# A change to a kernel

A Trainium2 kernel in Tile. Each change is traced through the code before it is run; then its result is given, and at the end why.

## The reference

~~~python
import math
import jax, jax.numpy as jnp
from jax import lax
import numpy as np
D_MODEL = 1024
BATCH = 1
SEQ = 1024
DEPTH = 1
CHUNK = 64
D_MIX = D_MODEL
SB_HEADS = 8
SB_HEAD_DIM = 64
D_SB = SB_HEADS * SB_HEAD_DIM
CONV_GROUPS = 8
D_CONV = D_MIX - D_SB
CONV_WIDTH = 3
D_FF = 2816
Q_BLOCK = 128
EPS = 1e-6
D_IN = 3 * D_SB + 3 * D_CONV
kernel_name = "hybrid_stickbreaking_shortconv_macaron"
def rmsnorm(x, g):
    xf = x.astype(jnp.float32)
    y = xf * lax.rsqrt(jnp.mean(xf * xf, axis=-1, keepdims=True) + EPS)
    return (y * g.astype(jnp.float32)).astype(x.dtype)
def swiglu(h, w_gate, w_up, w_down):
    return (jax.nn.silu(h @ w_gate) * (h @ w_up)) @ w_down
def stick_breaking_attention(q, k, v):
    b, h, s, d = q.shape
    n_blk = s // Q_BLOCK
    scale = 1.0 / math.sqrt(d)
    kf = k.astype(jnp.float32)
    vf = v.astype(jnp.float32)
    key_pos = jnp.arange(s)
    q_blocks = q.reshape(b, h, n_blk, Q_BLOCK, d).transpose(2, 0, 1, 3, 4)
    def one_block(args):
        q_blk, blk = args
        z = jnp.einsum('bhqd,bhkd->bhqk', q_blk.astype(jnp.float32), kf) * scale
        q_pos = blk * Q_BLOCK + jnp.arange(Q_BLOCK)
        strict = key_pos[None, :] < q_pos[:, None]
        log_beta = jax.nn.log_sigmoid(z)
        log_keep = jnp.where(strict, log_beta - z, 0.0)
        later = lax.cumsum(log_keep, axis=3, reverse=True) - log_keep
        a = jnp.where(strict, jnp.exp(log_beta + later), 0.0)
        return jnp.einsum('bhqk,bhkd->bhqd', a, vf)
    out = lax.map(one_block, (q_blocks, jnp.arange(n_blk)))
    return out.transpose(1, 2, 0, 3, 4).reshape(b, h, s, d).astype(q.dtype)
def short_conv_mixer(gate_b, gate_c, u, conv_w, conv_b):
    s = u.shape[1]
    xc = gate_c * u
    pad = jnp.pad(xc, ((0, 0), (CONV_WIDTH - 1, 0), (0, 0)))
    y = conv_b
    for i in range(CONV_WIDTH):
        y = y + pad[:, i:i + s, :] * conv_w[i]
    return gate_b * y
def hybrid_mixer(h, w_in, conv_w, conv_b, sb_out_norm, conv_out_norm, w_out):
    b, s, _ = h.shape
    proj = h @ w_in
    q, k, v, gate_b, gate_c, u = jnp.split(
        proj, [D_SB, 2 * D_SB, 3 * D_SB, 3 * D_SB + D_CONV, 3 * D_SB + 2 * D_CONV], axis=-1)
    def heads(t):
        return t.reshape(b, s, SB_HEADS, SB_HEAD_DIM).transpose(0, 2, 1, 3)
    y_sb = stick_breaking_attention(heads(q), heads(k), heads(v))
    y_sb = y_sb.transpose(0, 2, 1, 3).reshape(b, s, D_SB)
    y_conv = short_conv_mixer(gate_b, gate_c, u, conv_w, conv_b)
    y = jnp.concatenate([rmsnorm(y_sb, sb_out_norm), rmsnorm(y_conv, conv_out_norm)], axis=-1)
    return y @ w_out
def setup_inputs(seed: int = 0) -> dict:
    key = jax.random.key(seed)
    ks = jax.random.split(key, 20)
    def w(k, shape, fan_in):
        return jax.random.normal(k, shape, jnp.float32) * fan_in ** -0.5
    def gain(k, shape):
        return 1.0 + 0.02 * jax.random.normal(k, shape, jnp.float32)
    return {
        "x": jax.random.normal(ks[0], (BATCH, SEQ, D_MODEL), jnp.float32),
        "ffn1_norm": gain(ks[1], (DEPTH, D_MODEL)),
        "ffn1_w_gate": w(ks[2], (DEPTH, D_MODEL, D_FF), D_MODEL),
        "ffn1_w_up": w(ks[3], (DEPTH, D_MODEL, D_FF), D_MODEL),
        "ffn1_w_down": w(ks[4], (DEPTH, D_FF, D_MODEL), D_FF),
        "mix_norm": gain(ks[5], (DEPTH, D_MODEL)),
        "w_in": w(ks[6], (DEPTH, D_MODEL, D_IN), D_MODEL),
        "conv_w": w(ks[7], (DEPTH, CONV_WIDTH, D_CONV), CONV_WIDTH),
        "conv_b": 0.01 * jax.random.normal(ks[8], (DEPTH, D_CONV), jnp.float32),
        "sb_out_norm": gain(ks[9], (DEPTH, D_SB)),
        "conv_out_norm": gain(ks[10], (DEPTH, D_CONV)),
        "w_out": w(ks[11], (DEPTH, D_MIX, D_MODEL), D_MIX),
        "ffn2_norm": gain(ks[12], (DEPTH, D_MODEL)),
        "ffn2_w_gate": w(ks[13], (DEPTH, D_MODEL, D_FF), D_MODEL),
        "ffn2_w_up": w(ks[14], (DEPTH, D_MODEL, D_FF), D_MODEL),
        "ffn2_w_down": w(ks[15], (DEPTH, D_FF, D_MODEL), D_FF),
        "final_norm": gain(ks[16], (D_MODEL,)),
    }
def reference(x, ffn1_norm, ffn1_w_gate, ffn1_w_up, ffn1_w_down, mix_norm, w_in, conv_w, conv_b,
              sb_out_norm, conv_out_norm, w_out, ffn2_norm, ffn2_w_gate, ffn2_w_up, ffn2_w_down,
              final_norm):
    for l in range(DEPTH):
        x = x + 0.5 * swiglu(rmsnorm(x, ffn1_norm[l]), ffn1_w_gate[l], ffn1_w_up[l], ffn1_w_down[l])
        x = x + hybrid_mixer(rmsnorm(x, mix_norm[l]), w_in[l], conv_w[l], conv_b[l],
                             sb_out_norm[l], conv_out_norm[l], w_out[l])
        x = x + 0.5 * swiglu(rmsnorm(x, ffn2_norm[l]), ffn2_w_gate[l], ffn2_w_up[l], ffn2_w_down[l])
    return rmsnorm(x, final_norm)
_drawn_inputs = setup_inputs
def setup_inputs(seed=0):
    import zlib
    import numpy as np
    out = dict(_drawn_inputs(seed))
    spreads = {}
    factors = {'ffn1_norm': 5.002,
     'conv_b': 8.0,
     'sb_out_norm': 5.739,
     'conv_out_norm': 5.721,
     'ffn2_norm': 8.0,
     'final_norm': 2.855}
    for name, (base, spread) in spreads.items():
        noise = np.random.default_rng([zlib.crc32(name.encode()), seed]).standard_normal(out[name].shape)
        drawn = base * np.exp(spread * noise) if base else spread * noise
        out[name] = __import__('jax').numpy.asarray(drawn.astype(out[name].dtype))
    for name, factor in factors.items():
        out[name] = (out[name] * factor).astype(out[name].dtype)
    return out
~~~

## The kernel

This version passes the check below. Parts that the changes do not touch are left out, as marked.

~~~python
import heapq
import math
from contextlib import ExitStack
import concourse.bass as bass
import concourse.tile as tile
from concourse import mybir
from concourse.masks import make_identity
from concourse._compat import with_exitstack
F32 = mybir.dt.float32
F32R = mybir.dt.float32r
AF = mybir.ActivationFunctionType
ALU = mybir.AluOpType
PSUM = bass.MemoryType.PSUM
DRAM = bass.MemoryType.DRAM
P = 128
S = 1024
D = 1024
DFF = 2816
HEADS = 8
HD = 64
DSB = HEADS * HD
DCONV = 512
HALF = 512
EPS = 1e-6
NEG = -1.0e30
EXP_CAP = 2.0**43
STAGES = ((0, 0), (1, 0), (10, 4), (3, 1), (6, 2), (8, 3), (7, 2), (4, 1), (2, 0), (11, 5), (9, 3), (5, 1))
FILL = (0.769, 0.666, 0.641, 0.799)
FIRST, AHEAD = 16, 3
STRETCH = 3
@with_exitstack
def hybrid_block(ctx: ExitStack, tc: tile.TileContext, t: dict):
    nc = tc.nc
    NK = D // P
    NF = DFF // P
    const = ctx.enter_context(tc.tile_pool(name="const", bufs=1))
    sb = ctx.enter_context(tc.tile_pool(name="sb", bufs=1))
    ps = ctx.enter_context(tc.tile_pool(name="ps", bufs=1, space=PSUM))
    dr = ctx.enter_context(tc.tile_pool(name="dr", bufs=1, space=DRAM))
    uid = [0]
    def nm(s):
        uid[0] += 1
        return f"{s}_{uid[0]}"
    def s(dt=F32):
        return sb.tile([P, HALF], dt, name=nm("s"), tag="s", bufs=72)
    def w4(dt=F32R):
        return sb.tile([P, S], dt, name=nm("w"), tag="w", bufs=10)
    def bank():
        return ps.tile([P, HALF], F32, name=nm("ps"), tag="ps", bufs=8)
    def small(shape=(P, 4), dt=F32):
        return sb.tile(list(shape), dt, name=nm("sm"), tag="sm", bufs=16)
    pending, clock, seq = [], [0], [0]
    def after(n, fn, *args):
        seq[0] += 1
        heapq.heappush(pending, (clock[0] + n, seq[0], fn, args))
    def next_event():
        _, _, fn, args = heapq.heappop(pending)
        fn(*args)
    def need(have, key):
        while key not in have:
            next_event()
        return have[key]
    def mm(out, lhs, rhs, **kw):
        nc.tensor.matmul(out, lhs, rhs, **kw)
        clock[0] += 1
        while pending and pending[0][0] <= clock[0]:
            next_event()
    last_silu, last_scaled = [None], [None]
    def behind(inst, earlier):
        tc.add_manual_dep(inst.ins, earlier.ins.name,
                          mybir.DependencyInfo(mybir.DependencyClass.NoSync, mybir.DependencyReason.DATA),
                          reason="order of the queue")
    def f(ap):
        return ap.bitcast(F32)
    def exact(name, fill):
        raw = s()[:, :P]
        fill(raw)
        out = const.tile([P, P], F32R, name=name)
        return out, nc.vector.tensor_copy(out, raw)
    ones_r, _ = exact("ones_r", lambda a: nc.vector.memset(a, 1.0))
    ident_r, ident_done = exact("ident_r", lambda a: make_identity(nc, a))
    ident, ones = f(ident_r), f(ones_r)
    mhalf = const.tile([P, 4], F32, name="mhalf")
    nc.vector.memset(mhalf, -0.5)
    def tri(name, fill_ge, fill_lt):
        raw = s()[:, :P]
        nc.gpsimd.memset(raw, fill_ge)
        nc.gpsimd.affine_select(
            out=raw, in_=raw, compare_op=ALU.is_ge, fill=fill_lt, base=0,
            pattern=[[-1, P]], channel_multiplier=1,
        )
        out = const.tile([P, P], F32R, name=name)
        nc.vector.tensor_copy(out, raw)
        return out
# ... lines 95 to 97 left out
    for name, n in rows:
        part = int(name != "ffn1_norm")
        gcol[name] = part, g0.get(part, 0)
        g0[part] = g0.get(part, 0) + n
    def gains_in(part):
        raw = s()[: g0[part], :P]
        for name, n in rows:
            src = t[name]
            src = src.rearrange("l i (k p) -> (l i k) p", p=P) if name == "conv_w" else src.rearrange(
                "l (k p) -> (l k) p", p=P)
            if gcol[name][0] == part:
                at = gcol[name][1]
                nc.sync.dma_start(out=raw[at : at + n, :], in_=src)
        return raw
    def gains_turn(part, raw):
        n = g0[part]
        gains[part] = const.tile([P, n], F32, name=f"gains{part}")
        gp = bank()
        nc.tensor.transpose(out=gp[:, :n], in_=raw, identity=ident[:n, :n])
        inst = nc.vector.tensor_copy(gains[part], gp[:, :n])
        behind(inst, ident_done)
        return inst
    def gain(name, k):
        part, c = gcol[name]
        return gains[part][:, c + k : c + k + 1]
    def split(hi, lo, x):
        nc.scalar.copy(hi, x)
        nc.vector.tensor_tensor(out=lo, in0=x, in1=f(hi), op=ALU.subtract)
        return hi, lo
    def scaled_split(hi, lo, x, scale):
        last_scaled[0] = nc.scalar.activation(hi, x, AF.Identity, scale=scale)
        nc.vector.scalar_tensor_tensor(out=lo, in0=x, scalar=scale, in1=f(hi), op0=ALU.mult, op1=ALU.subtract)
        return hi, lo
    class Loads:
        def __init__(self):
            self.specs, self.raw = None, []
        def load(self):
            spec = next(self.specs, None)
            if spec is None:
                return
            raw = sb.tile([P, 2 * S], F32, name=nm("raw"), tag="raw", bufs=2)
            for c0, n, view, src in spec:
                nc.sync.dma_start(out=view(raw[:, c0 : c0 + n]), in_=src)
            self.raw.append((raw, max(c0 + n for c0, n, _, _ in spec)))
        def take(self):
            return self.raw.pop(0)
    L = Loads()
    class Stream:
        def __init__(self):
            self.left, self.ready = 0, []
        def prepare(self):
            if self.ready or not self.left:
                return
            self.left -= 1
            raw = L.take()[0][:, :S]
            self.ready.append(split(w4(), w4(), raw))
            L.load()
        def __call__(self, ahead=6):
            self.prepare()
            if ahead is not None:
                after(ahead, self.prepare)
            return self.ready.pop(0)
    W = Stream()
    def mm3(out, lhs, rhs, start, stop, **kw):
        mm(out, lhs[0], rhs[0], start=start, stop=False, **kw)
        yield
        mm(out, lhs[0], rhs[1], start=False, stop=False, **kw)
        yield
        mm(out, lhs[1], rhs[0], start=False, stop=stop, **kw)
        yield
    def wk(w, k):
        return (w[0][:, k * P : (k + 1) * P], w[1][:, k * P : (k + 1) * P])
# ... lines 170 to 182 left out
    def run(gen):
        for _ in gen:
            pass
    def hs(hf):
        return slice(hf * HALF, (hf + 1) * HALF)
    class Rms:
        def __init__(self, ntiles, stretch=1):
            self.stretch = stretch
            self.n, self.left, self.acc, self.res, self.then = ntiles * P, ntiles, None, {}, None
        def add(self, x):
            if self.acc is None:
                self.acc = s()
                nc.scalar.activation(self.acc, x, AF.Square)
            else:
                sq = s()
                nc.scalar.activation(sq, x, AF.Square)
                nc.vector.tensor_tensor(out=self.acc, in0=self.acc, in1=sq, op=ALU.add)
            self.left -= 1
            if not self.left:
                after(10 * self.stretch, self.sums)
        def sums(self):
            st = bank()
            for j in range(4):
                nc.tensor.matmul(st[:, j : j + 1], self.acc[:, j * P : (j + 1) * P], ones[:, 0:1],
                                 start=True, stop=True)
            after(4 * self.stretch, self.columns, st)
        def columns(self, st):
            col = self.res["col"] = rsqrt_mean(st[:, 0:4], 4, self.n)
            after(8 * self.stretch, self.diagonals, col)
        def diagonals(self, col):
# ... lines 213 to 219 left out
            nc.vector.tensor_copy(ch, col)
            nc.vector.tensor_tensor(out=cl, in0=col, in1=f(ch), op=ALU.subtract)
            dh, dl = s(F32R), s(F32R)
            for j in range(4):
# ... lines 224 to 226 left out
            after(8 * self.stretch, self.broadcast, dh, dl)
        def broadcast(self, dh, dl=None):
            o = bank()
            if dl is None:
                nc.tensor.matmul(o, ones, dh, start=True, stop=True)
            else:
                nc.tensor.matmul(o, ones_r, dh, start=True, stop=False)
                nc.tensor.matmul(o, ones_r, dl, start=False, stop=True)
            after(4 * self.stretch, self.rows, o)
        def rows(self, o):
            row = s()
            nc.scalar.copy(row, o)
            self.res["row"] = row
            if self.then:
                self.then(row)
    def rsqrt_mean(sums, n, nfeat):
        v = small()[:, :n]
        nc.vector.tensor_scalar(out=v, in0=sums, scalar1=1.0 / nfeat, scalar2=EPS, op0=ALU.mult, op1=ALU.add)
        r = small()[:, :n]
        nc.gpsimd.tensor_tensor(out=r, in0=v, in1=mhalf[:, :n], op=ALU.pow)
        return r
    def normed(x, g, rms, hi, lo):
        y = s()
        nc.vector.scalar_tensor_tensor(out=y, in0=x, scalar=g, in1=rms, op0=ALU.mult, op1=ALU.mult)
        return split(hi, lo, y)
    class Norm:
        def __init__(self, gname):
            self.gname, self.a, self.x = gname, {}, {}
            self.st = [Rms(NK), Rms(NK)]
        def feed(self, k, hf, src, x, delay=10):
            self.x[k, hf] = x
            self.a[k, hf] = scaled_split(s(F32R), s(F32R), src, gain(self.gname, k))
            after(delay, self.st[hf].add, x)
        def __call__(self, k, hf):
            return self.a[k, hf]
        def col(self, hf):
            return need(self.st[hf].res, "col")
        def row(self, hf):
            return need(self.st[hf].res, "row")
        def rescale(self, k, hf):
            normed(self.x.pop((k, hf)), gain(self.gname, k), self.row(hf), *self.a[k, hf])
    x_tiles = {}
    def xT(d, hf):
        if (d, hf) not in x_tiles:
            x_tiles[d, hf] = s()
        return x_tiles[d, hf]
    w_in, w_out = t["w_in"][0], t["w_out"][0]
    QCOL, KCOL, VCOL, BCOL, CCOL, UCOL = (i * DSB for i in range(6))
    NQ = NF // 2
    FACTORS = ("P2", "P1", "P3", "P6", "P7", "P5", "Q4")
    c_sp = [dr.tile([7, NQ, P, HALF], F32, name=f"c_sp{i}") for i in range(2)]
    UPTO = (2, 3, 3, 3, 5, 6, 6, 6, 8, 9, 9, 9) + (NQ,) * 4
    MADE = (21, 22, 25, 35, 42, 43, 46, 56, 63, 64, 67) + (7 * NQ,) * 5
    TURNS = [(i % 4, UPTO[i - 4] if i > 3 else 0, n) for i, n in enumerate(UPTO)]
    def part(c0, src, **kw):
        n = src.shape[0] // P
        c = src.shape[1]
        return c0, n * c, (lambda a: a.rearrange("p (k c) -> p k c", c=c)), src.rearrange("(k p) c -> p k c", p=P)
    def ffn_weights(i, pre, nstd):
        wg, wu, wd = (t[f"{pre}_w_{n}"][0] for n in ("gate", "up", "down"))
        for m in range(int(i == 0), nstd):
            for w in (wg, wu):
                yield [part(0, w[:, m * P : (m + 1) * P])]
        for m in range(nstd, NF):
            yield [part(j * S, w[:, m * P : (m + 1) * P]) for j, w in enumerate((wg, wu))]
        for j, (g, q0, q1) in enumerate(TURNS):
            if i:
                continue
            n = (q1 - q0) * P
            rows = wd[2 * q0 * P : 2 * q1 * P].rearrange("(k two p) c -> two p k c", two=2, p=P)
            yield [(b * n, n, (lambda a: a.rearrange("p (k c) -> p k c", c=P)),
                    rows[two, :, :, d * P : (d + 1) * P])
                   for b, (two, d) in enumerate(((1, g), (0, g), (1, g + 4), (0, g + 4)))]
        for q in range(NQ * i):
            yield [part(0, wd[2 * q * P : 2 * (q + 1) * P])]
    def mixer_weights():
        def columns(c0):
            return [part(0, w_in[:, c0 : c0 + P])]
        def pairs(p):
            for c0 in (QCOL, KCOL):
                yield columns(c0 + p * P)
        def gates(i):
            for c0 in (CCOL, UCOL):
                yield columns(c0 + i * P)
        for _ in range(2):
            for k in VORDER:
                yield [part(j * DSB, w_in[kk * P : (kk + 1) * P, VCOL : VCOL + DSB]) for j, kk in enumerate(k)]
        yield from pairs(0)
        for i in range(2):
            yield from gates(i)
            yield columns(BCOL + i * P)
            yield from pairs(i + 1)
        yield from gates(2)
        yield from pairs(3)
        yield from gates(3)
        for i in (2, 3):
            yield columns(BCOL + i * P)
        for k0 in (4, 4, 0):
            for c in range(4):
                yield [part(0, w_out[k0 * P : (k0 + 4) * P, c * 2 * P : (c + 1) * 2 * P])]
    VORDER = ((0, 4), (1, 5), (2, 6), (3, 7))
    STD = (3, 3)
    N_MIXER = 8 + 8 + 12 + 12
    def all_weights():
        yield from ffn_weights(0, "ffn1", STD[0])
        yield from mixer_weights()
        yield from ffn_weights(1, "ffn2", STD[1])
    L.specs = all_weights()
    def gated(g, act):
        o = [s(), s()]
        for hf in range(2):
            rms = act.row(hf)
            nc.vector.tensor_tensor(out=o[hf], in0=rms, in1=g[hf], op=ALU.mult)
            nc.scalar.activation(o[hf], o[hf], AF.Silu)
            nc.vector.tensor_tensor(out=o[hf], in0=o[hf], in1=rms, op=ALU.mult)
        return o
    def left(raw, n=HALF, late="P7"):
        a = {}
        def blk(i, m=1):
            return raw[:, i * n : (i + m) * n]
        def pair(dt=F32R):
            return w4(dt)[:, : 2 * n]
        def halves(hi, lo, *names):
            for i, name in enumerate(names):
                a[name] = (hi[:, i * n : (i + 1) * n], lo[:, i * n : (i + 1) * n])
        def two(ap):
            return ap.rearrange("p (n c) -> p n c", c=n)
        yield a
        halves(*split(pair(), pair(), blk(0, 2)), "P2", "P1")
        yield
        y = pair(F32)
        nc.vector.tensor_tensor(out=two(y), in0=two(blk(1, 2)), in1=blk(3).unsqueeze(1).to_broadcast([P, 2, n]),
                                op=ALU.add)
        nc.vector.tensor_tensor(out=blk(3), in0=y[:, :n], in1=blk(2), op=ALU.add)
        nc.vector.tensor_tensor(out=blk(0), in0=blk(3), in1=blk(0), op=ALU.add)
        yield
        def wide():
            hi, lo = pair(), pair()
            split(two(hi), two(lo), two(raw[:, : 4 * n])[:, 0::3])
            halves(hi, lo, "P3", "P6")
        def narrow():
            halves(*split(pair(), pair(), y), "P7", "P5")
        for step in (wide, narrow) if late == "P7" else (narrow, wide):
            step()
            yield
        a["Q4"] = split(s(F32R)[:, :n], s(F32R)[:, :n], blk(2))
        L.load()
        yield
    def left_back(g, q0, q1):
        a = {}
        n = (q1 - q0) * P
        def load(to, i):
            nc.sync.dma_start(out=to.rearrange("p (k c) -> p k c", c=P),
                              in_=c_sp[1][i, q0:q1, :, g * P : (g + 1) * P].rearrange("k p c -> p k c"))
        def begin(i):
            raw = w4(F32)[:, : 2 * n]
            for j in range(2):
                load(raw[:, j * n : (j + 1) * n], i + j)
            return raw
        yield a
        raw = begin(0)
        yield
        for i, after_it in ((0, 4), (4, 2), (2, 6)):
            now = raw
            if after_it < 6:
                raw = begin(after_it)
            else:
                raw = s()[:, :n]
                load(raw, 6)
            parts = split(w4()[:, : 2 * n], w4()[:, : 2 * n], now)
            for j in range(2):
                a[FACTORS[i + j]] = tuple(x[:, j * n : (j + 1) * n] for x in parts)
            yield
        a["Q4"] = split(s(F32R)[:, :n], s(F32R)[:, :n], raw)
        yield
    def right(x, y):
        b = {}
        yield b
        def parts(name, tiles):
            b[name] = [split(s(F32R), s(F32R), a) for a in tiles]
        def comb(out, i, j, op):
            nc.vector.tensor_tensor(out=out, in0=i, in1=j, op=op)
            return out
        def four(k0, hf):
            return [y(k0 + i, hf) for i in range(4)]
        b11 = four(4, 0)
        parts("P1", b11)
        yield
        b21 = four(0, 0)
        parts("P2", b21)
        yield
        b22, b12 = four(0, 1), four(4, 1)
        yield
        t3 = [comb(s(), b22[i], b12[i], ALU.subtract) for i in range(4)]
        parts("P7", t3)
        yield
        t1 = [comb(b11[i], b11[i], b12[i], ALU.subtract) for i in range(4)]
        parts("P5", t1)
        yield
        t2 = [comb(b12[i], t1[i], b22[i], ALU.add) for i in range(4)]
        parts("P6", t2)
        yield
        parts("Q4", [comb(b21[i], t2[i], b21[i], ALU.subtract) for i in range(4)])
        yield
        parts("P3", b22)
        yield
    BANK = {"P1": 0, "P2": 0, "P6": 1, "P7": 2, "Q4": 2, "P5": 3, "P3": 3}
    FEW, ALL = ("P1", "P6", "P2", "P7", "P5", "Q4", "P3"), ("P1", "P2", "P7", "P5", "P6", "Q4", "P3")
    class Blocks:
        def __init__(self, a, b, n):
            self.a, self.b, self.n, self.o, self.done = a, b, n, {}, set()
        def product(self, name):
            i = BANK[name]
            first = i not in self.o
            if first:
                self.o[i] = bank()
            o = self.o[i]
            for k in range(self.n):
                run(mm3(o, wk(self.a[name], k), self.b(name, k), first and k == 0,
                        k == self.n - 1 and name in ("P2", "P6", "Q4", "P3"), skip_group_check=True))
            self.done.add(name)
            return o
        def complete(self, name, *names):
            return name in names and set(names) <= self.done
    class Unit(Blocks):
        def __init__(self, a, b, out):
            super().__init__(a, lambda name, k: b[name][k], 4)
            self.out = out
        def do(self, name):
            o = self.product(name)
            if name == "P1":
                self.p1 = s()
                nc.scalar.copy(self.p1, o)
            if name == "P2":
                self.s0 = s()
                last_silu[0] = nc.scalar.activation(self.s0, o, AF.Silu)
            if name == "P6":
                self.u2 = self.p1
                nc.vector.tensor_tensor(out=self.u2, in0=self.p1, in1=o, op=ALU.subtract)
            if self.complete(name, "P6", "P7"):
                self.u3 = s()
                nc.vector.tensor_tensor(out=self.u3, in0=self.u2, in1=self.o[2], op=ALU.add)
            if self.complete(name, "P6", "P7", "P5"):
                nc.vector.tensor_tensor(out=self.u3, in0=self.u3, in1=self.o[3], op=ALU.add)
            if name == "Q4":
                u = s()
                nc.vector.tensor_tensor(out=u, in0=self.u2, in1=o, op=ALU.add)
                self.store(0, u, self.s0)
            if name == "P3":
                nc.vector.tensor_tensor(out=self.u2, in0=self.u2, in1=o, op=ALU.add)
                last_silu[0] = nc.scalar.activation(self.u2, self.u2, AF.Silu)
                self.store(1, self.u3, self.u2)
        def store(self, hf, u, g):
            nc.vector.scalar_tensor_tensor(out=u, in0=u, scalar=-0.5, in1=g, op0=ALU.mult, op1=ALU.mult)
            self.out(hf, u)
    class Aside:
        def __init__(self, i):
            self.sp, self.op = c_sp[i], ALU.add if i else ALU.subtract
            self.names = (("P1", "P5", "P2", "P3", "P7", "P6", "Q4"), ("P1", "P7", "P2", "Q4", "P5", "P6", "P3"))[i]
            self.raw = 0, 2, 3, (1 if i else None)
            self.even = {}
        def put(self, j, i, x):
            nc.gpsimd.dma_start(out=self.sp[FACTORS.index(self.names[i]), j], in_=x)
        def comb(self, out, x, y, op):
            nc.vector.tensor_tensor(out=out, in0=x, in1=y, op=op)
            return out
        def take(self, m, hf, x):
            j, odd = divmod(m, 2)
            if not odd:
                if not hf:
                    self.e0 = x
                    self.put(j, 0, x)
                else:
                    self.e1 = x
                    self.t1 = self.comb(s(), self.e0, x, self.op)
                    self.put(j, 1, self.t1)
            elif not hf:
                self.o0 = x
                self.put(j, 2, x)
            else:
                self.put(j, 3, x)
                t2 = self.comb(s(), self.t1, x, ALU.add)
                self.put(j, 5, t2)
                t3 = self.comb(self.e1, x, self.e1, self.op)
                self.put(j, 4, t3)
                t4 = self.comb(s(), t2, self.o0, self.op)
                self.put(j, 6, t4)
        def __call__(self, m):
            return lambda hf, x: self.take(m, hf, x)
    def gate_up(i, act, started, nstd):
        out = Aside(i)
        def hidden(m, o, u):
            for hf in range(2):
                nc.vector.scalar_tensor_tensor(out=o[hf], in0=o[hf], scalar=0.5, in1=u[hf], op0=ALU.mult,
                                               op1=ALU.mult)
                out.take(m, hf, o[hf])
        def normed_in_place(k, hf):
            x = act.x[k, hf]
            nc.vector.scalar_tensor_tensor(out=x, in0=x, scalar=gain(act.gname, k), in1=act.row(hf),
                                           op0=ALU.mult, op1=ALU.mult)
            return x
        rights = right(act.x, normed_in_place)
        b = next(rights)
        for m in range(nstd):
            if m == 0 and started:
                continue
            ahead = m == nstd - 1
            g, u = [bank(), bank()], [bank(), bank()]
            run(both(g, W(), NK, act))
            if m == 1 and started:
                hidden(0, gated(started[0], act), started[1])
            o = gated(g, act)
            if ahead:
                next(rights)
            run(both(u, W(), NK, act))
            hidden(m, o, u)
            if ahead:
                next(rights)
                next(rights)
        preps = [left(L.take()[0]) for _ in range(2)]
        units = [Unit(next(p), b, out(nstd + j)) for j, p in enumerate(preps)]
        for p in preps:
            next(p)
        for name in ALL:
            if name not in b:
                next(rights)
            for p in preps:
                next(p, None)
            for u in units:
                u.do(name)
        act.x.clear()
        x_tiles.clear()
        prep = left(L.take()[0])
        a = next(prep)
        run(prep)
        for m in range(nstd + 2, NF):
            unit = Unit(a, b, out(m))
            if m + 1 < NF:
                prep = left(L.take()[0])
                a = next(prep)
            else:
                prep = iter(())
                makers[i] = Prep(i)
                makers[i].begin(0)
            for n, name in enumerate(FEW):
                unit.do(name)
                next(prep, None)
                if i in makers:
                    makers[i].step()
                    makers[i].upto(UPTO[0] * (n + 1))
            run(prep)
        makers[i].end()
    ring, lefts = {}, {}
    ORDER = ("P1", "P7", "P5", "P6", "P2", "Q4", "P3")
    def rights_back(ahead=4):
        todo = [(q, name) for q in range(NQ) for name in ORDER]
        raws = []
        def load():
            q, name = todo[len(raws)]
            raws.append(s())
            nc.sync.dma_start(out=raws[-1], in_=c_sp[0][FACTORS.index(name), q])
        for i, (q, name) in enumerate(todo):
            while len(raws) < min(len(todo), i + ahead):
                load()
            ring.setdefault(q, {})[name] = split(s(F32R), s(F32R), raws[i])
            yield
    def rights_rows():
        def done(name, x):
            b[name] = split(s(F32R), s(F32R), x)
        def comb(out, x, y, op):
            nc.vector.tensor_tensor(out=out, in0=x, in1=y, op=op)
            return out
        for q in range(NQ):
            b = ring[q] = {}
            raw, _ = L.take()
            b11, b12, b21, b22 = (raw[:, i * HALF : (i + 1) * HALF] for i in range(4))
            done("P1", b11)
            comb(b11, b11, b12, ALU.subtract)
            yield
            done("P7", comb(b12, b22, b12, ALU.subtract))
            yield
            done("P5", b11)
            yield
            done("P6", comb(b11, b11, b22, ALU.add))
            yield
            done("P2", b21)
            comb(b21, b11, b21, ALU.subtract)
            yield
            done("Q4", b21)
            yield
            done("P3", b22)
            L.load()
            yield
    class Prep:
        def __init__(self, i):
            self.i, self.made, self.lefts = i, 0, iter(())
            self.rights = rights_rows() if i else rights_back()
        def upto(self, n):
            while self.made < n:
                next(self.rights)
                self.made += 1
        def begin(self, j):
            if j < len(TURNS):
                g, q0, q1 = TURNS[j]
                self.lefts = left_back(g, q0, q1) if self.i else left(L.take()[0], (q1 - q0) * P, "P3")
                lefts[j] = next(self.lefts)
        def step(self):
            next(self.lefts, None)
        def end(self):
            run(self.lefts)
    makers = {}
    class Turn(Blocks):
        kept = {}
        def __init__(self, j, acc, tiles):
            self.g, q0, q1 = TURNS[j]
            super().__init__(lefts[j], lambda name, k: ring[q0 + k][name], q1 - q0)
            self.first, self.last = q0 == 0, q1 == NQ
            self.acc, self.tiles = acc, tiles
        def add(self, i, hf, x):
            nc.gpsimd.dma_start(out=self.acc(self.g + 4 * i, hf), in_=x, accum_op=ALU.add)
        def do(self, name, ready):
            o = self.product(name)
            if name == "P1":
                if self.first:
                    self.kept[self.g] = s()
                    nc.scalar.copy(self.kept[self.g], o)
                else:
                    u = self.kept[self.g]
                    nc.vector.tensor_tensor(out=u, in0=u, in1=o, op=ALU.add)
            if name == "P6":
                u = self.kept[self.g]
                nc.vector.tensor_tensor(out=u, in0=u, in1=o, op=ALU.subtract)
            if self.last:
                self.end(name, o, ready)
                return
            if name == "P2":
                x = s()
                nc.scalar.copy(x, o)
                self.add(0, 0, x)
            if name == "P7":
                self.p7 = s()
                nc.scalar.activation(self.p7, o, AF.Copy, scale=-1.0)
            if name == "P5":
                nc.vector.tensor_tensor(out=self.p7, in0=self.p7, in1=o, op=ALU.subtract)
                self.add(1, 1, self.p7)
            if name == "Q4":
                x = s()
                nc.scalar.activation(x, o, AF.Copy, scale=-1.0)
                self.add(1, 0, x)
            if name == "P3":
                x = s()
                nc.scalar.copy(x, o)
                self.add(0, 1, x)
        def end(self, name, o, ready):
            x = lambda i, hf: self.tiles(self.g + 4 * i, hf)
            def comb(t, y, op):
                nc.vector.tensor_tensor(out=t, in0=t, in1=y, op=op)
            if name == "P6":
                u = self.kept.pop(self.g)
                comb(x(1, 1), u, ALU.subtract)
                ready(self.g + 4, 1)
                comb(x(1, 0), u, ALU.subtract)
                comb(x(0, 1), u, ALU.add)
            if name == "P2":
                comb(x(0, 0), o, ALU.add)
                ready(self.g, 0)
            if name in ("P7", "P5"):
                comb(x(1, 1), o, ALU.subtract)
            if name == "Q4":
                comb(x(1, 0), o, ALU.subtract)
                ready(self.g + 4, 0)
            if name == "P3":
                comb(x(0, 1), o, ALU.add)
                ready(self.g, 1)
    def down(i, acc, tiles, back, ready):
        prep = makers.pop(i)
        for j in range(len(TURNS)):
            k = j + 1
            prep.begin(k)
            if len(TURNS) - 4 <= k < len(TURNS):
                for hf in range(2):
                    back(k % 4, hf)
                    back(k % 4 + 4, hf)
            turn = Turn(j, acc, tiles)
            made = MADE[j - 1] if j else 7 * UPTO[0]
            for n, name in enumerate(ORDER):
                turn.do(name, ready)
                prep.step()
                prep.upto(made + (MADE[j] - made) * (n + 1) // 7)
            prep.end()
        ring.clear()
        lefts.clear()
    x_in = t["x"][0]
    x_sp = [dr.tile([NK, P, S], F32, name=f"x_sp{i}") for i in range(2)]
    act0 = Norm("ffn1_norm")
    xr = {}
    def rows_in(hf, c):
        for j in range(2):
            xr[hf, c, j] = s().rearrange("p (j c) -> p j c", j=2)
            nc.sync.dma_start(out=xr[hf, c, j], in_=x_in[hf * HALF + j * 2 * P : hf * HALF + (j + 1) * 2 * P,
                                                         c * 2 * P : (c + 1) * 2 * P].rearrange("(j p) c -> p j c", p=P))
    def turn(k, hf):
        tp = bank()
        for j in range(4):
            last = nc.tensor.transpose(out=tp[:, j * P : (j + 1) * P],
                                       in_=xr[hf, k // 2, j // 2][:, j % 2, (k % 2) * P : (k % 2 + 1) * P],
                                       identity=ident)
        x = xT(k, hf)
        act0.feed(k, hf, tp, x, 45 if hf else 50)
        (nc.scalar.copy if k % 2 else nc.vector.tensor_copy)(x, tp)
        nc.gpsimd.dma_start(out=x_sp[0][k][:, hs(hf)], in_=x)
        return last
    w0 = [(t[f"ffn1_w_{n}"][0][:, :P], w4(F32), w4(), w4()) for n in ("gate", "up")]
    def w0_in(part):
        for src, raw, _, _ in w0:
            nc.sync.dma_start(out=raw[:, hs(part)].rearrange("p (k c) -> p k c", c=P),
                              in_=src[hs(part)].rearrange("(k p) c -> p k c", p=P))
    def w0_split(i, part):
        _, raw, hi, lo = w0[i]
        inst = nc.scalar.copy(hi[:, hs(part)], raw[:, hs(part)])
        if part:
            behind(inst, last_scaled[0])
        behind(nc.vector.tensor_tensor(out=lo[:, hs(part)], in0=raw[:, hs(part)], in1=f(hi)[:, hs(part)],
                                       op=ALU.subtract), first_done[0])
    first = gains_in(0)
    rows_in(0, 0)
# ... lines 753 to 755 left out
    for hf, c in ((0, 2), (0, 3), (1, 0), (1, 1), (1, 2), (1, 3)):
        rows_in(hf, c)
    L.load()
    L.load()
    others = gains_in(1)
    idle = bank()
    def warm(n, earlier=None):
        for _ in range(n):
            inst = nc.tensor.matmul(idle[:, :P], ones, ones, start=True, stop=True)
            if earlier is not None:
                behind(inst, earlier)
    warm(7)
# ... lines 768 to 774 left out
    warm(2, turn(*turns.pop(0)))
    W.left = 2 * (STD[0] - 1)
    for k in range(NK):
        for o, w in ((g[0], wg), (u[0], wu)):
# ... lines 779 to 791 left out
    def x_back(d, hf):
        nc.sync.dma_start(out=xT(d, hf), in_=x_sp[0][d][:, hs(hf)])
    def to_mixer(d, hf):
        x = xT(d, hf)
        if hf:
            later.append((d, hf, x, x))
        else:
            act1.feed(d, hf, x, x)
        nc.gpsimd.dma_start(out=x_sp[1][d][:, hs(hf)], in_=x)
    later = []
    down(0, lambda d, hf: x_sp[0][d][:, hs(hf)], xT, x_back, to_mixer)
    table_set = nc.scalar.preload_act_table_set("natural_log_exp_and_others")
    behind(table_set, last_silu[0])
# ... lines 805 to 808 left out
    W.left = N_MIXER + 2 * STD[1]
    for hf in range(2):
# ... lines 811 to 834 left out
    y_sp = dr.tile([8, P, S], F32, name="y_sp")
    qk = {}
    def proj(w, hf, o):
        o.append(bank())
        for k in range(NK):
            yield from mm3(o[-1], wk(w, k), act1(k, hf), k == 0, k == NK - 1)
# ... lines 841 to 844 left out
        for hf in range(2):
# ... lines 846 to 856 left out
        for hf in range(2):
# ... lines 858 to 866 left out
    r_sp = dr.tile([NK, P, S], F32, name="r_sp")
    def to_rows(hf, i):
        for j in range(4):
            tp = bank()
            for q in range(4):
                nc.tensor.transpose(out=tp[:, q * P : (q + 1) * P], in_=xT(4 * i + q, hf)[:, j * P : (j + 1) * P],
                                    identity=ident)
            r = s()
            nc.scalar.copy(r, tp)
            nc.gpsimd.dma_start(out=r_sp[4 * hf + j][:, hs(i)], in_=r)
# ... lines 877 to 885 left out
        def scaled(i, rms):
            out = (s(F32R), s(F32R))
            g = gain("conv_out_norm" if k0 else "sb_out_norm", i)
            nc.vector.scalar_tensor_tensor(out=y[i], in0=y[i], scalar=g, in1=rms, op0=ALU.mult, op1=ALU.mult)
            yn[k0 + i, hf] = split(*out, y[i])
        def then(rms):
            for i in range(4):
                after(4 * i * STRETCH, scaled, i, rms)
        st.then = then
        return st
    def x_load(hf):
        for d in range(NK):
            nc.sync.dma_start(out=xT(d, hf), in_=x_sp[1][d][:, hs(hf)])
# ... lines 899 to 916 left out
    def conv_in(i):
# ... lines 918 to 920 left out
        for hf in range(2):
# ... lines 922 to 926 left out
        for hf in range(2):
            o = []
            yield from proj(w, hf, o)
            xc.append(sb.tile([P, HALF + 2], F32, name=nm("xc"), tag="xc", bufs=2))
# ... lines 931 to 939 left out
    def conv_out(w, i, hf):
        o = []
        yield from proj(w, hf, o)
        y = conv_y[i][hf]
        nc.vector.tensor_tensor(out=y, in0=y, in1=o[0], op=ALU.mult)
        if i < 2:
            nc.sync.dma_start(out=y_sp[4 + i][:, hs(hf)], in_=y)
    def conv(i):
        yield from conv_in(i)
        w = W()
        for hf in range(2):
            yield from conv_out(w, i, hf)
# ... lines 952 to 954 left out
        for hf in range(2):
# ... lines 956 to 966 left out
    def last_norm():
        last_y.append(group_norm(0, 1, {3: last_y[0]}))
    last_y = [None]
    def unit(head, hf, b, prev, y):
# ... lines 971 to 977 left out
        def mmu(out, lhs, rhs, start=False, stop=False):
            mm(out, lhs, rhs, start=start, stop=stop, skip_group_check=True)
        def scores():
            kst, qh, ql = qk[head]
            z = u["z"] = bank()
            kb = kst[b // 4][:, b % 4 * P : (b % 4 + 1) * P]
            mmu(z[:, cols], kb, qh[hf][:, cols], start=True)
            if diag:
                mmu(z[:, c0:c1], ident_r, negm)
            mmu(z[:, cols], kb, ql[hf][:, cols], stop=True)
        def exp_z():
            u["s"] = s()
            behind(nc.scalar.activation(u["s"][:, cols], u["z"][:, cols], AF.Exp), table_set)
        def cap():
            sc = u["s"][:, cols]
            nc.vector.tensor_scalar(out=sc, in0=sc, scalar1=EXP_CAP, scalar2=None, op0=ALU.min)
        def log():
            sc = u["s"][:, cols]
            nc.scalar.activation(sc, sc, AF.Ln, bias=1.0)
        def softplus():
            sc = u["s"][:, cols]
            nc.vector.tensor_tensor(out=sc, in0=sc, in1=u["z"][:, cols], op=ALU.max)
        def add_later():
            if prev is not None:
                sc = u["s"][:, c1:]
                nc.vector.tensor_tensor(out=sc, in0=sc, in1=prev["s"][:, c1:], op=ALU.add)
        def sum_hi():
            u["sh"] = s(F32R)
            nc.scalar.copy(u["sh"][:, cols], u["s"][:, cols])
        def sum_lo():
            u["sl"] = s(F32R)
            nc.vector.tensor_tensor(out=u["sl"][:, cols], in0=u["s"][:, cols], in1=f(u["sh"])[:, cols],
                                    op=ALU.subtract)
        def minus_sum():
            z = u["z"]
            if prev is not None:
                mmu(z[:, c1:], ntric, prev["sh"][:, c1:])
                mmu(z[:, c1:], ntric, prev["sl"][:, c1:])
            mmu(z[:, cols], ntri, u["sh"][:, cols])
            mmu(z[:, cols], ntri, u["sl"][:, cols], stop=True)
        def weights():
            u["ah"] = s(F32R)
            nc.scalar.activation(u["ah"][:, cols], u["z"][:, cols], AF.Exp)
            nc.scalar.activation(u["z"][:, cols], u["z"][:, cols], AF.Exp)
        def weights_lo():
            u["al"] = s(F32R)
            nc.vector.tensor_tensor(out=u["al"][:, cols], in0=u["z"][:, cols], in1=f(u["ah"])[:, cols],
                                    op=ALU.subtract)
# ... lines 1026 to 1048 left out
        for head, hf in ((2 * p, 0), (2 * p, 1), (2 * p + 1, 0), (2 * p + 1, 1)) if p < 3 else (
                (6, 0), (7, 0), (6, 1), (7, 1)):
# ... lines 1051 to 1058 left out
    done = 0
    def pump(n):
        nonlocal done
        while n > 0 and done < len(fill):
            if next(fill[done], fill) is fill:
                done += 1
            else:
                n -= 1
# ... lines 1067 to 1094 left out
    def rows_back(tt, hf):
        rows[tt, hf] = s()
        nc.sync.dma_start(out=rows[tt, hf], in_=r_sp[tt][:, hs(hf)])
# ... lines 1098 to 1116 left out
        for hf in range(2):
# ... lines 1118 to 1121 left out
_INS = ["x", "ffn1_norm", "ffn1_w_gate", "ffn1_w_up", "ffn1_w_down", "mix_norm", "w_in", "conv_w", "conv_b",
        "sb_out_norm", "conv_out_norm", "w_out", "ffn2_norm", "ffn2_w_gate", "ffn2_w_up", "ffn2_w_down",
        "final_norm"]
def kernel(**inputs):
# ... lines 1126 to 1132 left out
    for name in _INS:
        a = _np.ascontiguousarray(inputs[name])
        arrays[f"in_{name}"] = a
        t[name] = nc.dram_tensor(f"in_{name}", a.shape, _mybir.dt.from_np(a.dtype), kind="ExternalInput").ap()
    t["out"] = nc.dram_tensor("out_y", (1, S, D), _mybir.dt.float32, kind="ExternalOutput").ap()
# ... lines 1138 to 1142 left out
~~~

## The check

Each version is built for the chip and then run in the instruction-level simulator with its race detector on. The run must end, and the outputs must be finite and agree with the reference within bounds. A version can fail by a data race, a semaphore race, a deadlock, NaN or inf, wrong values, a read of memory that it has not written, or a refusal by the build. The simulator fills memory that was never written with NaN and refuses most reads of bytes that still belong to an earlier tile. Tile gives a tile its slot at its first write; tiles of one tag take their slots in the order in which the code first writes them, while other ready work may be reordered; a deadlock over slots is found when the kernel is built.

## Change 1, to the kernel above

~~~diff
--- before.py
+++ after.py
@@ -275,6 +275,7 @@
     NQ = NF // 2
     FACTORS = ("P2", "P1", "P3", "P6", "P7", "P5", "Q4")
     c_sp = [dr.tile([7, NQ, P, HALF], F32, name=f"c_sp{i}") for i in range(2)]
+    l_sp = dr.tile([4, 4, P, NQ, P], F32, name="l_sp")
     UPTO = (2, 3, 3, 3, 5, 6, 6, 6, 8, 9, 9, 9) + (NQ,) * 4
     MADE = (21, 22, 25, 35, 42, 43, 46, 56, 63, 64, 67) + (7 * NQ,) * 5
     TURNS = [(i % 4, UPTO[i - 4] if i > 3 else 0, n) for i, n in enumerate(UPTO)]
@@ -290,15 +291,15 @@
         for m in range(nstd, NF):
             yield [part(j * S, w[:, m * P : (m + 1) * P]) for j, w in enumerate((wg, wu))]
         for j, (g, q0, q1) in enumerate(TURNS):
+            n = (q1 - q0) * P
             if i:
+                yield [(b * n, n, (lambda a: a.rearrange("p (k c) -> p k c", c=P)), l_sp[b, g, :, q0:q1, :])
+                       for b in range(4)]
                 continue
-            n = (q1 - q0) * P
             rows = wd[2 * q0 * P : 2 * q1 * P].rearrange("(k two p) c -> two p k c", two=2, p=P)
             yield [(b * n, n, (lambda a: a.rearrange("p (k c) -> p k c", c=P)),
                     rows[two, :, :, d * P : (d + 1) * P])
                    for b, (two, d) in enumerate(((1, g), (0, g), (1, g + 4), (0, g + 4)))]
-        for q in range(NQ * i):
-            yield [part(0, wd[2 * q * P : 2 * (q + 1) * P])]
     def mixer_weights():
         def columns(c0):
             return [part(0, w_in[:, c0 : c0 + P])]
@@ -372,33 +373,6 @@
         a["Q4"] = split(s(F32R)[:, :n], s(F32R)[:, :n], blk(2))
         L.load()
         yield
-    def left_back(g, q0, q1):
-        a = {}
-        n = (q1 - q0) * P
-        def load(to, i):
-            nc.sync.dma_start(out=to.rearrange("p (k c) -> p k c", c=P),
-                              in_=c_sp[1][i, q0:q1, :, g * P : (g + 1) * P].rearrange("k p c -> p k c"))
-        def begin(i):
-            raw = w4(F32)[:, : 2 * n]
-            for j in range(2):
-                load(raw[:, j * n : (j + 1) * n], i + j)
-            return raw
-        yield a
-        raw = begin(0)
-        yield
-        for i, after_it in ((0, 4), (4, 2), (2, 6)):
-            now = raw
-            if after_it < 6:
-                raw = begin(after_it)
-            else:
-                raw = s()[:, :n]
-                load(raw, 6)
-            parts = split(w4()[:, : 2 * n], w4()[:, : 2 * n], now)
-            for j in range(2):
-                a[FACTORS[i + j]] = tuple(x[:, j * n : (j + 1) * n] for x in parts)
-            yield
-        a["Q4"] = split(s(F32R)[:, :n], s(F32R)[:, :n], raw)
-        yield
     def right(x, y):
         b = {}
         yield b
@@ -479,26 +453,47 @@
         def store(self, hf, u, g):
             nc.vector.scalar_tensor_tensor(out=u, in0=u, scalar=-0.5, in1=g, op0=ALU.mult, op1=ALU.mult)
             self.out(hf, u)
+    wd2 = t["ffn2_w_down"][0]
     class Aside:
         def __init__(self, i):
-            self.sp, self.op = c_sp[i], ALU.add if i else ALU.subtract
-            self.names = (("P1", "P5", "P2", "P3", "P7", "P6", "Q4"), ("P1", "P7", "P2", "Q4", "P5", "P6", "P3"))[i]
-            self.raw = 0, 2, 3, (1 if i else None)
-            self.even = {}
+            self.part = i
+            self.names = ("P1", "P5", "P2", "P3", "P7", "P6", "Q4")
         def put(self, j, i, x):
-            nc.gpsimd.dma_start(out=self.sp[FACTORS.index(self.names[i]), j], in_=x)
+            nc.gpsimd.dma_start(out=c_sp[self.part][FACTORS.index(self.names[i]), j], in_=x)
         def comb(self, out, x, y, op):
             nc.vector.tensor_tensor(out=out, in0=x, in1=y, op=op)
             return out
+        def weights(self, j):
+            if not self.part or j >= NQ:
+                return
+            self.w = [s() for _ in range(4)]
+            for i in range(4):
+                nc.sync.dma_start(out=self.w[i], in_=wd2[(2 * j + i // 2) * P : (2 * j + i // 2 + 1) * P, hs(i % 2)])
+        def differences(self, j):
+            if not self.part or j >= NQ:
+                return
+            b11, b12, b21, b22 = self.w
+            t1 = self.comb(b11, b11, b12, ALU.subtract)
+            self.put(j, 1, t1)
+            t3 = self.comb(b12, b22, b12, ALU.subtract)
+            self.put(j, 4, t3)
+            t2 = self.comb(b22, t1, b22, ALU.add)
+            self.put(j, 5, t2)
+            t4 = self.comb(b21, t2, b21, ALU.subtract)
+            self.put(j, 6, t4)
         def take(self, m, hf, x):
             j, odd = divmod(m, 2)
+            if self.part:
+                nc.gpsimd.dma_start(out=l_sp[2 * hf + 1 - odd, :, :, j, :].rearrange("g p c -> p g c"),
+                                    in_=x.rearrange("p (g c) -> p g c", c=P))
+                return
             if not odd:
                 if not hf:
                     self.e0 = x
                     self.put(j, 0, x)
                 else:
                     self.e1 = x
-                    self.t1 = self.comb(s(), self.e0, x, self.op)
+                    self.t1 = self.comb(s(), self.e0, x, ALU.subtract)
                     self.put(j, 1, self.t1)
             elif not hf:
                 self.o0 = x
@@ -507,9 +502,9 @@
                 self.put(j, 3, x)
                 t2 = self.comb(s(), self.t1, x, ALU.add)
                 self.put(j, 5, t2)
-                t3 = self.comb(self.e1, x, self.e1, self.op)
+                t3 = self.comb(self.e1, x, self.e1, ALU.subtract)
                 self.put(j, 4, t3)
-                t4 = self.comb(s(), t2, self.o0, self.op)
+                t4 = self.comb(s(), t2, self.o0, ALU.subtract)
                 self.put(j, 6, t4)
         def __call__(self, m):
             return lambda hf, x: self.take(m, hf, x)
@@ -568,9 +563,14 @@
                 prep = iter(())
                 makers[i] = Prep(i)
                 makers[i].begin(0)
+            pair, odd = divmod(m - nstd - 2, 2)
             for n, name in enumerate(FEW):
                 unit.do(name)
                 next(prep, None)
+                if n == 0 and not odd:
+                    out.weights(pair)
+                if n == 5 and not odd:
+                    out.differences(pair)
                 if i in makers:
                     makers[i].step()
                     makers[i].upto(UPTO[0] * (n + 1))
@@ -578,49 +578,26 @@
         makers[i].end()
     ring, lefts = {}, {}
     ORDER = ("P1", "P7", "P5", "P6", "P2", "Q4", "P3")
-    def rights_back(ahead=4):
+    def rights_back(part, ahead=4):
         todo = [(q, name) for q in range(NQ) for name in ORDER]
         raws = []
         def load():
             q, name = todo[len(raws)]
             raws.append(s())
-            nc.sync.dma_start(out=raws[-1], in_=c_sp[0][FACTORS.index(name), q])
+            src = c_sp[part][FACTORS.index(name), q]
+            if part and name in ("P1", "P2", "P3"):
+                m = 2 * q + int(name != "P1")
+                src = wd2[m * P : (m + 1) * P, hs(int(name == "P3"))]
+            nc.sync.dma_start(out=raws[-1], in_=src)
         for i, (q, name) in enumerate(todo):
             while len(raws) < min(len(todo), i + ahead):
                 load()
             ring.setdefault(q, {})[name] = split(s(F32R), s(F32R), raws[i])
             yield
-    def rights_rows():
-        def done(name, x):
-            b[name] = split(s(F32R), s(F32R), x)
-        def comb(out, x, y, op):
-            nc.vector.tensor_tensor(out=out, in0=x, in1=y, op=op)
-            return out
-        for q in range(NQ):
-            b = ring[q] = {}
-            raw, _ = L.take()
-            b11, b12, b21, b22 = (raw[:, i * HALF : (i + 1) * HALF] for i in range(4))
-            done("P1", b11)
-            comb(b11, b11, b12, ALU.subtract)
-            yield
-            done("P7", comb(b12, b22, b12, ALU.subtract))
-            yield
-            done("P5", b11)
-            yield
-            done("P6", comb(b11, b11, b22, ALU.add))
-            yield
-            done("P2", b21)
-            comb(b21, b11, b21, ALU.subtract)
-            yield
-            done("Q4", b21)
-            yield
-            done("P3", b22)
-            L.load()
-            yield
     class Prep:
         def __init__(self, i):
             self.i, self.made, self.lefts = i, 0, iter(())
-            self.rights = rights_rows() if i else rights_back()
+            self.rights = rights_back(i)
         def upto(self, n):
             while self.made < n:
                 next(self.rights)
@@ -628,7 +605,7 @@
         def begin(self, j):
             if j < len(TURNS):
                 g, q0, q1 = TURNS[j]
-                self.lefts = left_back(g, q0, q1) if self.i else left(L.take()[0], (q1 - q0) * P, "P3")
+                self.lefts = left(L.take()[0], (q1 - q0) * P, "P3")
                 lefts[j] = next(self.lefts)
         def step(self):
             next(self.lefts, None)
~~~

### Trace

1. Diff, in order.
   - `l_sp` is added: a DRAM tile [4, 4, P, NQ, P].
   - `ffn_weights` for i = 1 now yields 16 specs reading `l_sp`, in place of 11 row-pair specs of `wd`.
   - `left_back` is removed.
   - `Aside` drops the op and names of part 1. It gains `weights` (4 tiles of tag "s", loads on sync) and `differences` (vector combinations, stores to `c_sp[1]`). `take` for part 1 stores x into `l_sp`.
   - `gate_up` calls `out.weights(pair)` at n == 0 and `out.differences(pair)` at n == 5.
   - `rights_back` takes `part`; for part 1 it reads `wd2` or `c_sp[1]`.
   - `rights_rows` is removed.
   - `Prep` uses `rights_back` and `left` for both parts.

2. Layout of `l_sp`. The write is `l_sp[2 * hf + 1 - odd, :, :, j, :]`.
   - Odd with hf 0 gives b = 0, even with hf 0 gives 1, odd with hf 1 gives 2, and even with hf 1 gives 3.
   - The part-0 spec orders its blocks `((1, g), (0, g), (1, g + 4), (0, g + 4))`, which is the same order, with token tiles in the place of d tiles.
   - The write view is p, g, c of [128, 4, 128], and x is [128, 512] seen as p, g, c.
   - The read `l_sp[b, g, :, q0:q1, :]` is [128, q1-q0, 128], matching the raw view with c = P.
   - At most q1-q0 is 3, so 4·384 = 1536 columns of the 2048 in raw. Shapes agree.

3. Is the left algebra unchanged? Write e0, e1, o0, o1 for even/odd with hf 0/1.
   - The removed part-1 code stored P1 = e0, P7 = e0+e1, P2 = o0, Q4 = o1, P5 = o1+e1, P6 = e0+e1+o1, P3 = P6+o0.
   - In `left`, blk0 = o0, blk1 = e0, blk2 = o1, blk3 = e1. It forms P2 and P1 from blk0 and blk1, then y = (e0+e1, o1+e1) for P7 and P5. Next, blk3 becomes e0+e1+o1 for P6 and blk0 becomes that plus o0 for P3. Q4 is o1.
   - All seven match.

4. Does a prefetch of `l_sp` come before its writes in program order?
   - `left` calls `L.load()` at its end, with two raws in flight. Turn 0 is therefore loaded when `left` of m = 20 ends, during unit 19. It needs q 0 and 1, hence m 0 to 3, already stored.
   - Turn 1 loads during unit 20 and needs m 0 to 5. Turn 2 loads as turn 0's `left` finishes during unit 21, and needs the same rows.
   - q = 10 (m = 20 and 21) is first wanted by turn 12, long after unit 21. The DRAM dependencies run forward from writer to reader.

5. Right algebra against the removed `rights_rows`. With `self.w` = b11, b12, b21, b22:
   - t1 = b11-b12 goes to names[1] = P5, t3 = b22-b12 to names[4] = P7, t2 = t1+b22 to names[5] = P6, and t4 = t2-b21 to names[6] = Q4. These are the old formulas.
   - Direct reads: P1 is row tile 2q, half 0 (b11); P2 is row tile 2q+1, half 0 (b21); P3 is row tile 2q+1, half 1 (b22). All are right.
   - Overwriting order: b12 is consumed by t1 before t3 overwrites it, and b22 is read by t3 before t2 overwrites it. Values hold.

6. Who writes P7, P5, P6 and Q4 of `c_sp[1]`, and for which j? The only writer is `differences`, called under `pair, odd = divmod(m - nstd - 2, 2)` with `not odd`.
   - nstd is 3 and the loop is `range(nstd + 2, NF)`, so m runs from 5 to 21, which is 17 trips.
   - First trip: m = 5, divmod(0, 2) = (0, 0), pair 0. m = 6 gives odd and does nothing. m = 7 gives pair 1.
   - Middle trip: m = 13 gives divmod(8, 2) = (4, 0), pair 4.
   - Last trip: m = 21 gives divmod(16, 2) = (8, 0), pair 8.
   - Hence j = 0 to 8 are written. NQ = 22 // 2 = 11, so j = 9 and 10 are required too. The guard `j >= NQ` is never reached.
   - Does any other printed call write them? `take` for part 1 returns after its `l_sp` store, never reaching `put`. The calls for the two paired units at m = 3 and 4 go through `u.do` only. No other hunk calls `differences`.

7. Are those slots read?
   - `rights_back(1)` builds `todo` over `range(NQ)`. Item 63 is (9, "P1"), from `wd2`; item 64 is (9, "P7"), from `c_sp[1][4, 9]`.
   - `load` runs up to four ahead. In turn 8 MADE goes to 63, so item 62 is made and items through 65 are loaded: P7 and P5 of q = 9 come from bytes with no writer.
   - MADE then reaches 77, so all four products of q = 9 and 10 are loaded and split into `ring`.
   - Turn 12 is (0, 8, 11): its `Blocks` uses `ring[8 + k]` for k 0 to 2, so q = 9 and 10 multiply in P7, P5, P6 and Q4.
   - `c_sp[0]` is a separate DRAM tile with its own name, so the first FFN's values do not stand in for them. Unwritten bytes hold the simulator's NaN. The high half, the low half and every accumulation that takes them become NaN, and `end` folds those into the output rows.

8. Slots of tag "s" (72).
   - While units run in part 1, b holds 7·4·2 = 56. At n = 5 there are also p1, s0, u3 and u (4), two left Q4 pairs (4) and w (4): 68.
   - In unit 21 each finished name frees 8, while the ring gains 4 beside 4 raws, so the total falls. No slot cycle shows.

9. Ordering and legality. The new stores go from SBUF to DRAM on gpsimd and the new loads are plain float32 on sync; the Trainium skill allows plain copies from both. Vector operands are SBUF float32 starting at partition 0. Tile places the waits for RAW and WAR on the w tiles and the DRAM tiles. No race appears.

10. Weighing. The layout, signs, prefetch and slots hold. The certain fault is the pair count: nine pairs are produced where eleven are consumed, on every schedule. The read does touch never-written DRAM, and the described simulator fills such memory with NaN. The forecast is that NaN turns up in the second FFN's down product and reaches the output, with the unwritten read as the alternative label.

Verdict before the run: it produces NaN or inf (chance of passing: 3 in 100).

### Result

The version produced NaN or inf.

~~~text
NonfiniteError: c_sp1_80 has 65536 nan elements, 100%
~~~

## Trying a fix

Step 6 found it, with step 7 naming the reads. The message's c_sp1 is `c_sp[1]`, and its 65536 elements are one [P, HALF] block, 128 × 512, wholly unwritten. The repair must supply pairs 9 and 10: one pair per trip from m = 5 covers all eleven.

~~~diff
--- before.py
+++ after.py
@@ -564,11 +564,11 @@
                 makers[i] = Prep(i)
                 makers[i].begin(0)
-            pair, odd = divmod(m - nstd - 2, 2)
+            pair = m - nstd - 2
             for n, name in enumerate(FEW):
                 unit.do(name)
                 next(prep, None)
-                if n == 0 and not odd:
+                if n == 0:
                     out.weights(pair)
-                if n == 5 and not odd:
+                if n == 5:
                     out.differences(pair)
                 if i in makers:
~~~

Pairs 0 to 10 are now stored in trips m = 5 to 15, before the reads that begin at m = 21; the guard `j >= NQ` stops the remaining six trips. Each trip's four `self.w` tiles have their last use at n = 5, before the next four are written, so the peak stays at the trace's 68 of 72. The remaining risk is a slot cycle from the denser loads or a value fault hidden by the NaN; both look small. Chance of passing: 92 in 100.

The patched version passed the check.

The pass confirms that writing all eleven pairs in trips m = 5 to 15 cures the fault, with no added ordering. No slot deadlock was found; the count of 68 is not itself proven, and the patched version was not run on a chip. The patch gives up the rest trip between two pairs. A slower spacing too would need all eleven pairs made, and every `put` before its load in program order.

## Why change 1 failed

The deciding rule comes from the code: each `c_sp[1]` slice that `rights_back(1)` loads needs an earlier `put`, and for P7, P5, P6 and Q4 only `differences` supplies one. Before the change `rights_rows` made these four in SBUF for every q in `range(NQ)`, so no spilled slice could be missing.

On a chip (not run) the kernel would multiply whatever those DRAM bytes held, so its output could not be trusted.

The trace in hindsight. The forecast was right, by the real cause. Step 6 decided it, and step 7 carried it to item 64 and the look-ahead of turn 8; its numbers recount correctly.

Step 10 is not borne out in place: NaN "turns up in the second FFN's down product and reaches the output". The run stopped with a message about `c_sp1_80`, the spill tile itself, not a product made from it. The spread to the output, which step 7 also describes, was not shown.

The other numbers recount: 16 specs, 1536 columns, 17 trips, 56 tiles in `b`. The pass of the patched version bears out the outcome of steps 2 to 5, 8 and 9 for the simulator only. No second fault showed. The calls of `gate_up` are in left-out lines: `nstd` = 3 is read from the printed `STD`, and step 8's count takes it that no other tile of tag "s" is live there.

To carry over. When production of spilled data is moved into a loop with another trip count, list the indices produced from the first to the last trip and compare them with the full range the consumer loads; a guard such as `j >= NQ` catches only an excess.
